# A change to a kernel

A Trainium2 kernel in Tile. Each change is traced through the code before it is run; then its result is given, and at the end why.

## The inputs

From the reference program:

~~~python
D_MODEL = 1024
BATCH = 1
SEQ = 1024
DEPTH = 1
EPS = 1e-6
CHUNK = 128
GM_GROUPS = 8
GM_GROUP_DIM = 64
GM_WIDTH = GM_GROUPS * GM_GROUP_DIM
WINDOW = 128
Q_HEADS = 8
KV_HEADS = 2
Q_PER_KV = Q_HEADS // KV_HEADS
HEAD_DIM = 64
ATTN_WIDTH = Q_HEADS * HEAD_DIM
KV_WIDTH = KV_HEADS * HEAD_DIM
REL_BUCKETS = 32
REL_MAX_EXACT = REL_BUCKETS // 2
REL_MAX_DIST = 128
N_GROUPS_MOE = 4
EXPERTS_PER_GROUP = 4
N_EXPERTS = N_GROUPS_MOE * EXPERTS_PER_GROUP
TOP_K = 2
EXPERT_FF = 512
MASK_VALUE = -1e30
SPLIT_SIZES = (GM_WIDTH, GM_WIDTH, ATTN_WIDTH, KV_WIDTH, KV_WIDTH, D_MODEL, D_MODEL)
SPLIT_POINTS = tuple(int(v) for v in np.cumsum(SPLIT_SIZES)[:-1])
IN_WIDTH = int(sum(SPLIT_SIZES))
kernel_name = "hybrid_gmlp_swa_sink_hiermoe_block"
_drawn_inputs = setup_inputs
def setup_inputs(seed: int = 0) -> dict:
    key = jax.random.key(seed)
    ks = jax.random.split(key, 20)
    f32 = jnp.float32
    nrm = lambda k, shape, scale: jax.random.normal(k, shape, f32) * scale
    L = DEPTH
    return {
        "x": jax.random.normal(ks[0], (BATCH, SEQ, D_MODEL), f32),
        "attn_norm_g": 1.0 + nrm(ks[1], (L, D_MODEL), 0.02),
        "w_in": nrm(ks[2], (L, D_MODEL, IN_WIDTH), D_MODEL ** -0.5),
        "gm_v_norm_g": 1.0 + nrm(ks[3], (L, GM_WIDTH), 0.02),
        "gm_w_spatial": nrm(ks[4], (L, GM_GROUPS, CHUNK, CHUNK), CHUNK ** -0.5),
        "gm_b_spatial": 1.0 + nrm(ks[5], (L, GM_GROUPS, CHUNK), 0.02),
        "attn_sinks": nrm(ks[6], (L, Q_HEADS), 0.5),
        "rel_bias": nrm(ks[7], (REL_BUCKETS, Q_HEADS), 0.5),
        "w_proj_a": nrm(ks[8], (L, GM_WIDTH, D_MODEL), GM_WIDTH ** -0.5),
        "w_proj_b": nrm(ks[9], (L, ATTN_WIDTH, D_MODEL), ATTN_WIDTH ** -0.5),
        "w_out": nrm(ks[10], (L, D_MODEL, D_MODEL), D_MODEL ** -0.5),
        "ffn_norm_g": 1.0 + nrm(ks[11], (L, D_MODEL), 0.02),
        "router_group_w": nrm(ks[12], (L, D_MODEL, N_GROUPS_MOE), D_MODEL ** -0.5),
        "router_group_b": nrm(ks[13], (L, N_GROUPS_MOE), 0.01),
        "router_expert_w": nrm(ks[14], (L, N_GROUPS_MOE, D_MODEL, EXPERTS_PER_GROUP), D_MODEL ** -0.5),
        "router_expert_b": nrm(ks[15], (L, N_GROUPS_MOE, EXPERTS_PER_GROUP), 0.01),
        "expert_w_gate": nrm(ks[16], (L, N_EXPERTS, D_MODEL, EXPERT_FF), D_MODEL ** -0.5),
        "expert_w_up": nrm(ks[17], (L, N_EXPERTS, D_MODEL, EXPERT_FF), D_MODEL ** -0.5),
        "expert_w_down": nrm(ks[18], (L, N_EXPERTS, EXPERT_FF, D_MODEL), EXPERT_FF ** -0.5),
        "final_norm_g": 1.0 + nrm(ks[19], (D_MODEL,), 0.02),
    }
def setup_inputs(seed=0):
    import zlib
    import numpy as np
    out = dict(_drawn_inputs(seed))
    spreads = {}
    factors = {'attn_norm_g': 2.819,
     'gm_v_norm_g': 25.859,
     'gm_b_spatial': 14.624,
     'attn_sinks': 49.842,
     'router_group_b': 42.664,
     'router_expert_b': 64.0,
     'final_norm_g': 8.038,
     'ffn_norm_g': 8.0}
    for name, (base, spread) in spreads.items():
        noise = np.random.default_rng([zlib.crc32(name.encode()), seed]).standard_normal(out[name].shape)
        drawn = base * np.exp(spread * noise) if base else spread * noise
        out[name] = __import__('jax').numpy.asarray(drawn.astype(out[name].dtype))
    for name, factor in factors.items():
        out[name] = (out[name] * factor).astype(out[name].dtype)
    return out
~~~

## The kernel

This version passes the check below. Parts that the changes do not touch are left out, as marked.

~~~python
# ... lines 1 to 3 stand in the diff
import concourse.tile as tile
from concourse import mybir
from concourse._compat import with_exitstack
from concourse.masks import make_identity
F32 = mybir.dt.float32
F32R = mybir.dt.float32r
BF16 = mybir.dt.bfloat16
I32 = mybir.dt.int32
AF = mybir.ActivationFunctionType
ALU = mybir.AluOpType
AX = mybir.AxisListType
PSUM = bass.MemoryType.PSUM
DRAM = bass.MemoryType.DRAM
P = 128
H = P // 2
S = 1024
D = 1024
KT = D // P
NT = S // P
HT = 4
HS = HT * P
NH = 8
HD = 64
GM = 512
NG = 8
NE = 16
NGRP = 4
FF = 512
FK = FF // P
EPS = 1e-6
NEG = -1e30
CAP = S
XW = D + 8
# ... lines 37 to 58 stand in the diff
LOAD_AFTER = {
    **{g: (g + 9,) for g in range(4)}, 4: (15, 16), 5: (17, 18, 19), 6: (13,), 7: (), 8: (14,),
    **{g: (g + 11,) for g in range(9, 13)}, 13: (), 14: (),
}
RSQRT_SEED = float(0x5F3759DF) - 2.0**31 - 13 / 27 * 2.0**23
def dram_ap(ap, offset, dims):
    return bass.AP(tensor=ap.tensor, offset=ap.offset + offset, ap=dims)
@with_exitstack
def kernel_body(
    ctx: ExitStack,
    tc: tile.TileContext,
    x: bass.AP,
    attn_norm_g: bass.AP,
    w_in: bass.AP,
    gm_v_norm_g: bass.AP,
# ... lines 74 to 94 left out
):
# ... lines 96 to 107 left out
    h_d = dram.tile([S, D], F32, name="h_d")
    bias_1 = dram.tile([NH, 384], F32, name="bias_1")
    bias_d = dram.tile([NH, P, 384], F32, name="bias_d")
    const = ctx.enter_context(tc.tile_pool(name="const", bufs=1))
    small = ctx.enter_context(tc.tile_pool(name="small", bufs=2))
# ... lines 113 to 115 left out
    slots = ctx.enter_context(tc.tile_pool(name="slots", bufs=12))
    ps = ctx.enter_context(tc.tile_pool(name="ps", bufs=1, space=PSUM))
# ... lines 118 to 133 left out
        return slots.tile(shape, dt, tag="s8", name=name)
# ... lines 135 to 140 left out
    ident = const.tile([P, P], F32, name="ident")
    make_identity(nc, ident)
    def split_hi_lo(hi, lo, src, scale=None):
        if scale is None:
            nc.scalar.activation(hi, src, AF.Copy)
            return nc.vector.tensor_tensor(lo, src, hi, ALU.subtract)
        nc.scalar.activation(hi, src, AF.Copy, scale=scale)
        return nc.vector.scalar_tensor_tensor(lo, src, scale, hi, ALU.mult, ALU.subtract)
# ... lines 149 to 164 left out
    def keep_warm(bank, n):
        warm = bank("ps_warm")
        for _ in range(n):
            nc.tensor.transpose(warm[:, 0:P], ident, ident)
# ... lines 169 to 188 left out
    def first_row(p):
        if p == len(first_rows_of):
            first_rows_of.append(
                nc.values_load(
                    base_i[0:1, p : p + 1], engines=[mybir.EngineType.SP],
                    min_val=0, max_val=(NE - 1) * CAP,
# ... lines 195 to 197 left out
    class Granules:
# ... lines 199 to 201 left out
        def srcs(self, g):
            p, k = divmod(g, 12)
            if k < KT:
                rows = bass.ds(first_row(p) + k * P, P)
                return [(lambda r: r[:, 0:FF], wg[rows, :]), (lambda r: r[:, FF : 2 * FF], wu[rows, :])]
            return [(lambda r: r, wd[bass.ds(first_row(p) // 2 + (k - KT) * P, P), :])]
        def load(self, g):
# ... lines 209 to 217 left out
            elif at == "early":
                raw = early[0][:, 1, :]
# ... lines 220 to 234 left out
        def high(self, g):
            while len(self.split_tiles) <= g:
                self.take(len(self.split_tiles))
            scale = {"scale": g2T[:, g % 12 : g % 12 + 1]} if g % 12 < KT else {}
            nc.scalar.activation(self.split_tiles[g][:, 0, :], self.raw[g], AF.Copy, **scale)
# ... lines 240 to 247 left out
        def fill(self, g):
            self.high(g)
            self.low(g)
        def load_others(self, g):
            for more in LOAD_AFTER.get(g, (g + 9,)):
                self.load(more)
        def split(self, g):
            self.fill(g)
            self.load_others(g)
    granules = Granules()
    early = []
# ... lines 259 to 278 left out
    def setup_consts(nat):
        rows = (NGRP + 1) * KT
        pt = ps_tp("ps_const")
        for e in range(4):
            nc.tensor.transpose(
                pt[:, e * rows : (e + 1) * rows],
                nat[:, 0:512].rearrange("r (p e) -> r e p", e=4)[:, e, :], ident[0:rows, 0:rows],
            )
        turned = pt[:, 4 * rows : 4 * rows + KT + NG]
        nc.tensor.transpose(turned, nat[0 : KT + NG, 512:640], ident[0 : KT + NG, 0 : KT + NG])
        nc.vector.tensor_copy(g2T, turned[:, 0:KT])
        nc.vector.tensor_copy(bsT, turned[:, KT : KT + NG])
        by_e = pt[:, 0 : 4 * rows].rearrange("p (e x) -> p e x", x=rows)
# ... lines 292 to 314 left out
    ebase = misc[:, 16:32]
# ... lines 316 to 322 left out
    moe = None
    own = islot = cnt_i = dup_i = dup2_i = start_i = base_i = most_i = rank_at = None
    with ExitStack() as dctx:
# ... lines 326 to 350 left out
        def setup_ws(hf):
            wsT = slot8([P, 2, NG, P], F32R, f"wsT_{hf}")
            for hh in range(2):
# ... lines 354 to 362 left out
                for g in range(4):
                    nc.tensor.transpose(pt[:, g * P : (g + 1) * P], w[:, g, :], ident)
                sl = slice(4 * hh, 4 * hh + 4)
# ... lines 366 to 412 left out
        def normed_rows(hf):
# ... lines 414 to 421 left out
            def rstd_steps(i):
                n = n0 + i
                xns[i] = tmp4([P, D], F32, f"xn_{n}")
                ssq = small.tile([P, 1], F32, tag="ssq", name=f"n1_{n}_ssq")
                nc.scalar.activation(xns[i], xts[i], AF.Square, accum_out=ssq)
                ms = small.tile([P, 1], F32, tag="ms", name=f"n1_{n}_ms")
                yield nc.vector.tensor_scalar(ms, ssq, 1.0 / D, EPS, ALU.mult, ALU.add)
                rstds[i] = small.tile([P, 1], F32, tag="rstd", name=f"n1_{n}_rstd")
                yield from rsqrt_steps(rstds[i][:], ms[:], 1, f"n1_{n}")
            def scale(i, gB1):
                nc.vector.scalar_tensor_tensor(xns[i], xts[i], rstds[i], gB1, ALU.mult, ALU.mult)
            def transposed(i):
                for q in range(2):
                    pt = ps_tp(f"ps_x_{n0 + i}_{q}")
                    for k in range(4):
                        nc.tensor.transpose(
                            pt[:, k * P : (k + 1) * P], xns[i][:, (4 * q + k) * P : (4 * q + k + 1) * P], ident
                        )
                    sl = (slice(None), slice(None), slice(i * P, (i + 1) * P))
# ... lines 441 to 443 left out
            return xh, load, rstd_steps, scale, transposed
# ... lines 445 to 448 left out
        def gmlp_v(hf, xh, gmg):
            vln = [slot8([P, HT, GM], F32R, f"vln{i}_{hf}") for i in range(2)]
            accs, acts = {}, []
            def products(i, gs, j):
                t = slice(i * P, (i + 1) * P)
# ... lines 454 to 461 left out
            def normed(i):
# ... lines 463 to 473 left out
                split_hi_lo(vln[0][:, i, :], vln[1][:, i, :], gv, scale=rs[:, 0:1])
# ... lines 475 to 478 left out
        def first_input():
            with tc.manual_schedule(
                engines={
                    mybir.EngineType.SP, mybir.EngineType.Activation, mybir.EngineType.DVE,
                    mybir.EngineType.PE, mybir.EngineType.Pool,
                }
            ):
                keep_warm(ps_sc, WARM)
                xh, load, rstd_steps, scale, transposed = normed_rows(0)
# ... lines 488 to 493 left out
                scale(0, gB1)
# ... lines 495 to 502 left out
                scale(1, gB1)
# ... lines 504 to 511 left out
                scale(2, gB1)
# ... lines 513 to 516 left out
                for i in range(1, HT):
# ... lines 518 to 522 left out
                    if i == 1:
                        run(rstd_steps(3))
                        scale(3, gB1)
# ... lines 526 to 529 left out
        def second_input():
            xh, load, rstd_steps, scale, transposed = normed_rows(1)
            load(0)
            gB1 = load_gB(attn_norm_g[0], "gB1_1")
            for i in range(HT):
                run(rstd_steps(i))
                scale(i, gB1)
# ... lines 537 to 548 left out
        def half(hf, xh, vln, first):
            t0 = hf * HT
            halves = [slice(0, HD), slice(HD, P)]
            tiles = [slice(i * P, (i + 1) * P) for i in range(HT)]
# ... lines 553 to 557 left out
            raws, nat, of_bias = first or ({}, None, None)
            w = col_granule(f"k_{hf}", C_K, raws.get("k"))
# ... lines 560 to 571 left out
            w = col_granule(f"v_{hf}", C_VV, raws.get("v"))
# ... lines 573 to 576 left out
            def values():
                pt = ps_tp(f"ps_vt_{hf}")
                for i in range(HT):
                    nc.tensor.transpose(pt[:, i * P : (i + 1) * P], vT[:, i * P : (i + 1) * P], ident)
# ... lines 581 to 587 left out
            def queries(c, k):
                w, pc = gs[k // 2], slice(c * P, (c + 1) * P)
# ... lines 590 to 598 left out
            for c in range(4):
                for k in (KT - 2, KT - 1):
                    last = queries(c, k)
                for g in range(2):
                    lo = split_hi_lo(
                        qS[g][halves[g], c, :], qS[g][halves[1 - g], c, :], accs[c][halves[g]],
                        scale=HD ** -0.5,
# ... lines 606 to 613 left out
            for g2 in range(NG // 2):
                pp = ps_mm(f"ps_sv_{hf}_{g2}")
                for j in range(2):
                    g = 2 * g2 + j
                    dsl = slice(g * HD, (g + 1) * HD)
# ... lines 619 to 631 left out
            for i in range(HT):
# ... lines 633 to 641 left out
                for k in range(4):
                    nc.tensor.transpose(pt[:, k * P : (k + 1) * P], sv[:, i, k * P : (k + 1) * P], ident)
                sl = (slice(None), slice(None), tiles[i])
# ... lines 645 to 647 left out
            def attn_probs(i, g):
                n = t0 + i
# ... lines 650 to 656 left out
                for j in range(2):
# ... lines 658 to 662 left out
                    for c2 in range(2):
                        c = 2 * j + c2
                        h = 4 * g + c
                        nc.vector.tensor_tensor_reduce(
                            out=sc[:, c, 0:kw], in0=pp[:, c2 * 256 : c2 * 256 + kw],
                            in1=bias[:, h, b0 : b0 + kw], scale=-1.0, scalar=nsinks[:, h : h + 1],
                            op0=ALU.add, op1=ALU.min, accum_out=nm[:, c : c + 1],
                        )
                        nc.scalar.activation(
                            sc[:, c, 0:kw], sc[:, c, 0:kw], AF.Exp, bias=nm[:, c : c + 1], scale=-1.0,
# ... lines 673 to 685 left out
            def attn_values(i, g, sc):
                n = t0 + i
# ... lines 688 to 690 left out
                for kb in range(nk):
                    pt = ps_tp(f"ps_pt_{n}_{g}_{kb}")
                    for c in range(4):
                        nc.tensor.transpose(
                            pt[:, c * P : (c + 1) * P], sc[:, c, kb * P : (kb + 1) * P], ident
# ... lines 696 to 699 left out
                    for part in range(2):
                        nc.tensor.matmul(
                            pv, vt[:, vb, g, :], pT[:, part, :],
                            start=kb + part == 0, stop=kb == nk - 1 and part == 1,
# ... lines 704 to 709 left out
            def gate(br, j, c_gate):
# ... lines 711 to 714 left out
                return th, nc.scalar.activation(th, acc, AF.Tanh, scale=0.5)
            def proj(br, j, wp, srcT):
                acc = ps_mm(f"ps_p{br}{j}_{hf}")
                pc = slice((j % 2) * P, (j % 2 + 1) * P)
# ... lines 719 to 724 left out
            def wp_granule(br, j):
                cs = slice(j * P, (j + 2) * P)
# ... lines 727 to 753 left out
            for j in range(KT):
# ... lines 755 to 763 left out
                for i in range(HT):
                    split_hi_lo(ms[i][:, 0, j, :], ms[i][:, 1, j, :], dst[:, tiles[i]], scale=0.5)
            if hf == 1:
                nonlocal moe
                dctx.close()
                moe = ctx.enter_context(tc.tile_pool(name="moe", bufs=2))
# ... lines 770 to 772 left out
            for i in range(HT):
                nc.sync.dma_start(hs[i // 2][:, i % 2, :], x[(t0 + i) * P : (t0 + i + 1) * P, :])
            xh_next = None
            ssq = small.tile([P, 2, HT], F32, tag="ssq4", name=f"ssq4_{hf}")
            lg = small.tile([P, HT + 2, 20], F32, tag="lg", bufs=1, name=f"lg_{hf}")
            for nh in range(2):
                gs = row_granules(f"wo{nh}_{hf}_", w_out, nh * 512)
                if hf == 1 and nh == 0:
                    early.append(slot8([P, 2, D], F32, "early"))
                    for g in range(9):
                        granules.load(g)
                for i in range(HT):
                    acc = ps_mm(f"ps_o_{hf}_{nh}_{i}")
                    proj_rows(
                        acc, lambda k: ms[i][:, 0, k, :], lambda k: ms[i][:, 1, k, :], gs,
                    )
                    h = hs[i // 2][:, i % 2, nh * 512 : (nh + 1) * 512]
                    nc.vector.tensor_tensor(h, acc, h, ALU.add)
                    last = hf == 1 and nh == 1
                    if hf == 1:
                        for g in SPLIT_AT[nh][i]:
                            granules.split(g)
# ... lines 795 to 804 stand in the diff
                    routed = {i: i for i in range(HT)} if hf == 1 else {1: 0, 3: 2}
                    if nh == 0 or i not in routed:
                        nc.vector.tensor_copy(lg[:, (HT + i // 2) if nh else i, :], pl)
                    else:
                        first = routed[i]
                        steps = route(
                            t0 + first, [hs[t // 2][:, t % 2, :] for t in range(first, i + 1)],
                            ssq[:, :, first : i + 1], lg[:, first : i + 1, :],
                            lg[:, HT + first // 2, :], pl,
                        )
                        if last and i == HT - 2:
                            while next(steps) != t0 + first:
                                pass
                            waiting = steps
                        else:
                            both = [waiting, steps] if last and i == HT - 1 else [steps]
                            for _ in take_turns(*both):
                                pass
                if hf == 0 and nh == 0:
                    xh_next = second_input()
            return xh_next
        def setup_moe():
            nonlocal own, islot, cnt_i, dup_i, dup2_i, start_i, base_i, most_i, rank_at
            own = moe.tile([P, NE, 4], F32, tag="own", bufs=1, name="own")
            for e in range(2):
                nc.gpsimd.memset(own[:, e, :], 0.0)
                nc.gpsimd.memset(own[:, e, e : e + 1], 1.0)
            islot = moe.tile([P, P], BF16, tag="islot", bufs=1, name="islot")
            slot = moe.tile([P, 256], F32, tag="hid", name="slot")[:, 0:P].bitcast(I32)
            nc.gpsimd.iota(slot, pattern=[[1, P]], base=0, channel_multiplier=0)
            nc.vector.tensor_copy(islot, slot)
            ints = moe.tile([P, 6, NE], I32, tag="ints", bufs=1, name="ints")
# ... lines 837 to 848 stand in the diff
            for k in range(4):
                nc.tensor.matmul(
                    pl[:, 0:20], hT[:, k * P : (k + 1) * P], rw[:, 4 * nh + k, :],
                    start=(k == 0), stop=(k == 3),
                )
            return pl[:, 0:20]
        def small_tile(shape, tag, n):
            return small.tile([P, *shape], F32, tag=tag, name=f"{tag}_{n}")
        def take_turns(*chains):
            chains = list(chains)
            while chains:
                for c in list(chains):
                    if next(c, chains) is chains:
                        chains.remove(c)
                    else:
                        yield
        def first_max(mx, oh, vals, name):
            full = list(oh.shape)
            tag = "g" if name[0] == "g" else "e"
            wide = (slice(None),) * (len(full) - 1) + (None,)
            t = small.tile(full, F32, tag=f"ft_{tag}", name=f"ft_{name}")
            r = small.tile(full[:-1], F32, tag=f"fr_{tag}", name=f"fr_{name}")
            d = desc4[(slice(None),) + (None,) * (len(full) - 2) + (slice(None),)].to_broadcast(full)
            yield nc.vector.tensor_reduce(mx, vals, AX.X, ALU.max)
            yield nc.vector.tensor_tensor(t, vals, mx[wide].to_broadcast(full), ALU.is_ge)
            yield nc.vector.tensor_tensor(t, t, d, ALU.mult)
# ... lines 875 to 881 stand in the diff
                    xlate[k // 4][:, k % 4 * P : (k % 4 + 1) * P], rows[:, k * P : (k + 1) * P], oh,
                    start=first and k % 4 == 0, stop=stop and k % 4 == 3,
                )
        def route(n, hs, ssq, lg, lg_first, pl):
            T = len(hs)
            if n == LATE[0]:
                nc.gpsimd.dma_start(early[0][:, 0, :], xs_d[0:P, 0:D])
            for i, h in enumerate(hs):
                nc.scalar.dma_start(h_d[(n + i) * P : (n + i + 1) * P, :], h)
            ms = small_tile([T], "ms2", n)
            yield nc.vector.tensor_tensor(ms, ssq[:, 0, :], ssq[:, 1, :], ALU.add)
            yield nc.vector.tensor_scalar(ms, ms, 1.0 / D, EPS, ALU.mult, ALU.add)
# ... lines 894 to 901 stand in the diff
                rows.append(row)
                nc.scalar.activation(row[:, 0:D], h, AF.Copy, scale=r)
                if n + i in LATE:
                    oh = moe.tile([P, 256], F32, tag="hid", name=f"place_{n}")[:, 0:P]
                    late.append((row, oh))
                nc.gpsimd.tensor_copy(row[:, D + 4 : D + 5].bitcast(I32), ids[:, n + i : n + i + 1])
                nc.gpsimd.memset(row[:, D + 5 : XW], 0.0)
            if n == LATE[-1]:
                granules.high(10)
            l = small_tile([T, 20], "l", n)
            el, gl = small_tile([4 * T, 4], "el", n), small_tile([T, 4], "gl", n)
            elv = el[:].rearrange("p (t g) e -> p t (g e)", t=T)
            for i in range(T):
                r = rstd[:, i : i + 1]
# ... lines 916 to 918 left out
                else:
# ... lines 920 to 922 left out
                    a, b = pl, l[:, i, :]
                for dst, c in ((elv[:, i, :], slice(4, 20)), (gl[:, i, :], slice(0, 4))):
# ... lines 925 to 933 left out
            if n in LATE:
# ... lines 935 to 943 left out
                    gohw[:, :, None].to_broadcast([P, 4 * T, 4]), ALU.mult,
                )
            def ranks():
                yield nc.vector.scalar_tensor_tensor(el2, oh1, -3e38, el, ALU.mult, ALU.add)
                yield from first_max(v2, oh2, el2, f"b{n}")
                expert_onehot(1, oh2)
                yield
                nc.vector.tensor_tensor(eb, eoh[:, 0], eoh[:, 1], ALU.add)
                for i in range(T):
                    o = pr[:, i * NE : (i + 1) * NE]
                    nc.tensor.matmul(o, up_b, eb[:, i, :], start=True, stop=False)
                    if i == 1:
                        nc.tensor.matmul(o, ones_b, eb[:, 0, :], start=False, stop=False)
                    nc.tensor.matmul(o, ones_b, ecum, start=False, stop=True)
# ... lines 958 to 964 stand in the diff
                for i in range(T if n < NT - 1 else 0):
                    yield nc.vector.tensor_tensor(ecum, ecum, eb[:, i, :], ALU.add)
            def weights():
                yield nc.vector.tensor_tensor(
                    ge, gl, gm[:, :, None].to_broadcast([P, T, 4]), ALU.subtract
                )
                nc.scalar.activation(ge, ge, AF.Exp)
                if n == LATE[-1]:
                    granules.high(11)
                expert_onehot(0, oh1)
                yield
                yield nc.vector.tensor_tensor(dv, v2, v1, ALU.subtract)
                yield nc.vector.tensor_tensor(dv, dv, gohw, ALU.mult)
                yield nc.vector.tensor_reduce(
# ... lines 979 to 981 left out
                if n == LATE[-1]:
                    granules.high(12)
                yield nc.vector.tensor_reduce(gsum, ge, AX.X, ALU.add)
            yield from take_turns(ranks(), weights())
            yield n
            sf = small_tile([2, T], "sf", n)
            rk = small_tile([T, NE], "rk", n)
            sp, cw = (
                small.tile([P, 2, T, NE], F32, tag="sp", bufs=3, name=f"{name}_{n}") for name in ("sp", "cw")
            )
            si = small.tile([P, 2, T], I32, tag="si", name=f"si_{n}")
            def places():
                nc.vector.tensor_tensor(
                    rk, pr[:, 0 : T * NE].rearrange("p (t e) -> p t e", e=NE),
                    ebase[:, None, :].to_broadcast([P, T, NE]), ALU.add,
                )
                if n in LATE:
                    yield nc.vector.tensor_scalar(
# ... lines 1000 to 1006 stand in the diff
                yield nc.vector.tensor_copy(si, sf)
            def row_weights():
                yield nc.vector.scalar_tensor_tensor(w[:, 1], e2, 1.0, gsum, ALU.add, ALU.mult)
                yield nc.vector.reciprocal(w[:, 0], w[:, 1])
                yield nc.vector.tensor_tensor(w[:, 1], w[:, 0], e2, ALU.mult)
                for j in range(2):
                    yield nc.vector.tensor_tensor(
                        cw[:, j], eoh[:, j], w[:, j, :, None].to_broadcast([P, T, NE]), ALU.mult
                    )
                yield nc.vector.tensor_tensor(cw[:, 0], cw[:, 0], cw[:, 1], ALU.add)
                for i in range(T):
                    yield nc.vector.tensor_reduce(
                        rows[i][:, D : D + 4], cw[:, 0, i].rearrange("p (g e) -> p e g", e=4),
                        AX.X, ALU.add,
                    )
            yield from take_turns(places(), row_weights())
            for i in range(T):
                for j in range(2):
                    put = nc.gpsimd.indirect_dma_start(
                        out=xs_d[:],
                        out_offset=bass.IndirectOffsetOnAxis(ap=si[:, j, i : i + 1], axis=0),
                        in_=rows[i], in_offset=None,
# ... lines 1029 to 1044 left out
        late = []
        counts = []
        xlate = []
# ... lines 1048 to 1055 left out
    def order_experts():
# ... lines 1057 to 1066 left out
        nc.vector.scalar_tensor_tensor(key, cnt, float(NE * CAP), ebase, ALU.mult, ALU.subtract)
        for e in range(2):
            nc.vector.memset(key[:, e : e + 1], float((4 - e) * S * NE * CAP))
# ... lines 1070 to 1074 left out
            at = square_tile("at")
            nc.vector.tensor_tensor(at, inner(rank), outer(rank_at), ALU.is_equal)
            return at
        at = at_places()
        base = moe.tile([P, NE], F32, tag="base", bufs=1, name="base")
        nc.vector.tensor_tensor(big, at, inner(ebase), ALU.mult)
# ... lines 1081 to 1083 left out
        big, at = square_tile("big_2"), at_places()
# ... lines 1085 to 1087 left out
        most = row_tile([1], "rk", "most")
        nc.vector.tensor_reduce(most, cnt, AX.X, ALU.max)
        nc.vector.tensor_copy(most_i[:, 0:1], most)
# ... lines 1091 to 1093 left out
        place_tables(slice(2, NE), base)
        yield
    def place_tables(ps, base):
        n = ps.stop - ps.start
        cn = cnt[:, ps]
        st = small.tile([P, n], F32, tag="el2", name=f"st_{n}")
        nc.vector.tensor_scalar(st, cn, float(-P), 0.0, ALU.add, ALU.max)
        nc.vector.tensor_tensor(start_i[:, ps], st, base[:, ps], ALU.add)
        dup = small.tile([P, n], F32, tag="oh1", name=f"dup_{n}")
        nc.vector.tensor_scalar(dup, cn, float(P - 1), None, ALU.add)
        up = small.tile([P, n], I32, tag="oh2", name=f"up_{n}")
        nc.vector.tensor_copy(up, dup)
        nc.vector.tensor_scalar(up, up, 7, 7, ALU.logical_shift_right, ALU.logical_shift_left)
        nc.vector.tensor_tensor(dup, up, cn, ALU.subtract)
        for rows, to in ((iota_p, dup_i), (iota_h, dup2_i)):
            far = small.tile([P, n], F32, tag="oh2", name=f"far_{n}")
            nc.vector.tensor_scalar(far, dup, rows, float(NOWHERE), ALU.is_gt, ALU.mult)
            nc.vector.tensor_copy(to[:, ps], far)
    def load_x(src, name, xt=None, **kw):
        if xt is None:
            xt = moe.tile([P, XW], F32, tag="yt", bufs=1, name=f"xt_{name}")
        nc.sync.dma_start(xt, src, **kw)
        return xt
    def transpose_x(xt, name, first=4, meta_src=None, xT=None, pts=None):
# ... lines 1118 to 1125 left out
        for q in range(len(pts), 2):
            pt = ps_tp(f"ps_xT_{name}_{q}")
            for k in range(4):
                nc.tensor.transpose(
                    pt[:, k * P : (k + 1) * P], xt[:, (4 * q + k) * P : (4 * q + k + 1) * P], ident
# ... lines 1131 to 1133 left out
        pieces = [(0, first), (first, 4), (4, 8)] if first < 4 else [(0, 4), (4, 8)]
# ... lines 1135 to 1139 left out
    def gate_up_of(xT, e, accs):
        gu = [
            g[:].rearrange("p s (m f) -> p s m f", f=FF)
            for g in granules.split_tiles[12 * e : 12 * e + KT]
        ]
        def gate_up(f, k):
            fs = slice(f * 256, (f + 1) * 256)
# ... lines 1147 to 1152 left out
        xT, meta, e, dup, name, at=None, keep=False, bank=ps_mm, bank_T=ps_sc, accs=None, done=0
    ):
        at = at or (lambda step: None)
        dn = granules.split_tiles[12 * e + KT : 12 * e + 12]
# ... lines 1157 to 1164 left out
        def hidden_T(f, hid):
            pt = bank_T(f"ps_hT_{name}_{f}")
            for k in range(2):
                nc.tensor.transpose(pt[:, k * P : (k + 1) * P], hid[:, k * P : (k + 1) * P], ident)
            ks = slice(2 * f, 2 * f + 2)
# ... lines 1170 to 1177 left out
        for k in range(4, KT):
            gate_up(0, k)
            if k % 2:
                at(("f0", k))
# ... lines 1182 to 1184 left out
        at(("f1", 5))
# ... lines 1186 to 1190 left out
        nc.vector.tensor_tensor_reduce(
            out=parts, in0=meta[:, 0:4], in1=own[:, e, :], scale=1.0, scalar=0.0,
            op0=ALU.mult, op1=ALU.add, accum_out=cw,
        )
        at(("f1", 7))
        ys = [bank(f"ps_y_{name}_{nh}") for nh in range(2)]
        def down(k):
            order = [(nh, i) for nh in range(2) for i in range(3)]
            if k == 0:
                order.sort(key=lambda o: o[1] == 2)
            for nh, i in order:
                a, b = ((0, 0), (0, 1), (1, 0))[i]
                nc.tensor.matmul(
                    ys[nh], hT[:, a, k, :], dn[k][:, b, nh * 512 : (nh + 1) * 512],
# ... lines 1205 to 1217 left out
        yt = moe.tile([P, XW], F32, tag="yt", bufs=1, name=f"yt_{name}")[:, 0:D]
        nc.scalar.activation(yt[:, 0:512], ys[0], AF.Copy, scale=cw)
        nc.scalar.activation(yt[:, 512:D], ys[1], AF.Copy, scale=cw)
# ... lines 1221 to 1224 left out
        nc.gpsimd.indirect_dma_start(
            out=h_d[:], out_offset=bass.IndirectOffsetOnAxis(ap=idx, axis=0),
            in_=yt, in_offset=None, bounds_check=S - 1, oob_is_err=False, compute_op=ALU.add,
# ... lines 1228 to 1230 left out
    def count_of(e):
        return nc.values_load(cnt_i[0:1, e : e + 1], min_val=0, max_val=S)
    def last_rows(e, n):
        start = nc.values_load(
            start_i[0:1, e : e + 1], engines=[mybir.EngineType.SP],
            min_val=0, max_val=NE * CAP - P,
        )
        meta = moe.tile([P, 8], F32, tag="meta2", bufs=1, name=f"meta2_{e}")
        for part in (slice(0, H), slice(H, P)):
            nc.sync.dma_start(meta[part], xs_d[bass.ds(start + H, H), D:XW], cond=n > P)
# ... lines 1241 to 1245 left out
    def half_tile(xt, xT, meta, e, name, fill):
        w = granules.split_tiles[12 * e : 12 * e + 12]
        gu = [g[:].rearrange("p s (m f) -> p s m f", f=FF) for g in w[:KT]]
        dn = w[KT:]
        hi, lo = slice(0, H), slice(H, P)
        pt = ps_tp(f"ps_xT_{name}")
        for k in range(KT):
            nc.tensor.transpose(pt[:, k * H : (k + 1) * H], xt[lo, k * P : (k + 1) * P], ident[lo, lo])
        xT = xT[:, 0]
        ptk = pt[:].rearrange("p (k t) -> p k t", t=H)
        for ks in (slice(0, 2), slice(2, KT)):
# ... lines 1257 to 1260 left out
        nc.vector.tensor_tensor_reduce(
            out=parts, in0=meta[:, 0:4], in1=own[:, e, :], scale=1.0, scalar=0.0,
# ... lines 1263 to 1283 left out
        def hidden_T(f, hid):
            pt = ps_tp(f"ps_hT_{name}_{f}")[:, 0:P]
            for k in range(2):
                nc.tensor.transpose(
                    pt[:, k * H : (k + 1) * H], hid[:, k * P : (k + 1) * P], ident[hi, hi]
                )
            ks = slice(2 * f, 2 * f + 2)
            split_hi_lo(hT[:, ks, hi], hT[:, ks, lo], pt.rearrange("p (k t) -> p k t", t=H))
        def down(k):
            for nh in range(2):
                for b in range(2):
                    nc.tensor.matmul(
                        ys[nh], hT[:, k, :], dn[k][:, b, nh * 512 : (nh + 1) * 512],
# ... lines 1297 to 1307 left out
        ys = [ps_sc(f"ps_y_{name}_{nh}") for nh in range(2)]
# ... lines 1309 to 1312 left out
        yt = moe.tile([P, XW], F32, tag="yt", bufs=1, name=f"yt_{name}")[hi, 0:D]
        for nh in range(2):
            cs = slice(nh * 512, (nh + 1) * 512)
            low = tmp2(f"ylow_{name}_{nh}")[hi]
            nc.scalar.activation(low, ys[nh][lo], AF.Copy, scale=cw[lo])
            nc.vector.scalar_tensor_tensor(yt[:, cs], ys[nh][hi], cw[hi], low, ALU.mult, ALU.add)
        nc.gpsimd.indirect_dma_start(
            out=h_d[:], out_offset=bass.IndirectOffsetOnAxis(ap=idx[hi], axis=0),
            in_=yt, in_offset=None, bounds_check=S - 1, oob_is_err=False, compute_op=ALU.add,
        )
    def hint(label, stays):
        tc.mark_branch_hint_location(label, hint=stays, engines=[mybir.EngineType.PE])
    def last_tile(e, n, xlast, mlast, fill):
        banks = {"bank": ps_sc, "bank_T": ps_tp}
        xT = xT_last
        def beside(step):
            if step == ("f1", 7):
# ... lines 1330 to 1340 left out
    def middle_tile(own_p, base, start):
        name = "mid"
        xm = granules.raw[18]
        nc.sync.dma_start(xm, xs_d[bass.ds(start, P), 0:D])
        xT, meta = transpose_x(xm, name, meta_src=xs_d[bass.ds(start, P), D:XW], xT=xT_last)
        def weights(k):
            raw, w = granules.raw[19 + k % 5], granules.split_tiles[12 + k % 3]
# ... lines 1348 to 1355 left out
        for k in range(KT):
            w = weights(k)[:].rearrange("p s (m f) -> p s m f", f=FF)
            for f in range(2):
                fs = slice(f * 256, (f + 1) * 256)
# ... lines 1360 to 1364 left out
        for f in range(2):
# ... lines 1366 to 1369 left out
            for k in range(2):
                nc.tensor.transpose(pt[:, k * P : (k + 1) * P], hid[:, k * P : (k + 1) * P], ident)
            ks = slice(2 * f, 2 * f + 2)
# ... lines 1373 to 1377 left out
        nc.vector.tensor_tensor_reduce(
            out=parts, in0=meta[:, 0:4], in1=own_p, scale=1.0, scalar=0.0,
            op0=ALU.mult, op1=ALU.add, accum_out=cw,
        )
        ys = [ps_sc(f"ps_y_{name}_{nh}") for nh in range(2)]
        for k in range(FK):
            w = weights(KT + k)
            for nh in range(2):
                cs = slice(nh * 512, (nh + 1) * 512)
                mm3(ys[nh], hT[:, 0, k, :], hT[:, 1, k, :], w[:, 0, cs], w[:, 1, cs], k == 0, k == FK - 1)
        yt = moe.tile([P, XW], F32, tag="yt", bufs=1, name=f"yt_{name}")[:, 0:D]
        for nh in range(2):
            nc.scalar.activation(yt[:, nh * 512 : (nh + 1) * 512], ys[nh], AF.Copy, scale=cw)
        nc.gpsimd.indirect_dma_start(
            out=h_d[:], out_offset=bass.IndirectOffsetOnAxis(ap=meta[:, 4:5].bitcast(I32), axis=0),
            in_=yt, in_offset=None, bounds_check=S - 1, oob_is_err=False, compute_op=ALU.add,
        )
    def middle_tiles():
# ... lines 1396 to 1398 left out
        with tc.For_i(0, NE, 1) as p:
            p = nc.s_assert_within(p, 0, NE - 1, skip_runtime_bounds_check_because="0 <= p < NE")
            now = moe.tile([P, 8], F32, tag="meta", bufs=4, name="now")
            now_i = now[0:1, 0:2].bitcast(I32)
            nc.sync.dma_start(now_i, tables[:, bass.ds(p, 1)].rearrange("a b -> b a"))
            nc.sync.dma_start(now[:, 4:8], own[:, bass.ds(p, 1), :])
            n = nc.values_load(now_i[0:1, 0:1], min_val=0, max_val=S)
            with tc.If(n > 2 * P):
                base = nc.values_load(
                    now_i[0:1, 1:2], engines=[mybir.EngineType.SP], min_val=0, max_val=(NE - 1) * CAP
                )
                with tc.For_i(1, (n - 1) // P, 1) as j:
                    middle_tile(now[:, 4:8], base, nc.s_assert_within(
                        j * P + base, 0, NE * CAP - P,
                        skip_runtime_bounds_check_because="1 <= j < (n - 1) // P <= 7",
# ... lines 1414 to 1444 stand in the diff
            if k == 0:
                for g in first:
                    granules.split(g)
        last_tile(e, n, *lasts, fill)
        got = {}
        def ahead(step):
            if e == 0 and step == ORDER_AT:
# ... lines 1452 to 1467 stand in the diff
                else:
                    granules.low(g)
                    granules.load_others(g)
            if step == ("y", 2) and e + 2 < NE:
                got["next"] = first_rows(e + 2)
        expert_tile(xT, meta, e, None, f"{e}", ahead, accs=accs, done=2)
        n, *lasts = got["n"]
        xT, meta = got["x"]
        xnext = got.get("next")
    with tc.If(got["most"] > 2 * P, label="many"):
        middle_tiles()
    e = NE - 1
    junk = granules.split_tiles[12][:, 0, :]
    fgB = moe.tile([P, XW], F32, tag="yt", bufs=1, name="fgB")[:, 0:D]
    nc.sync.dma_start(fgB, final_norm_g.partition_broadcast(P))
    def token_rows(meta, dup, name, tag="raw"):
# ... lines 1484 to 1493 left out
        nc.gpsimd.indirect_dma_start(
            out=hr, out_offset=None, in_=h_d[:],
            in_offset=bass.IndirectOffsetOnAxis(ap=idx, axis=0),
            bounds_check=S - 1, oob_is_err=False,
        )
        return hr, idx
    def square(x, ssq):
        n = x.shape[-1]
        nc.scalar.activation(junk[:, 0:n], x, AF.Square, scale=D ** -0.5, accum_out=ssq)
    def rstd_steps(rstd, ms, n, name):
        yield nc.vector.tensor_scalar(ms, ms, EPS, None, ALU.add)
        yield from rsqrt_steps(rstd[:], ms, n, f"n3_{name}")
    def final_scale(row, rstd, g):
        nc.vector.scalar_tensor_tensor(row, row, rstd, g, ALU.mult, ALU.mult)
    def add_rows(ys, cw, rows, name, ghi=None):
        ssq = small.tile([P, 2], F32, tag="nm", name=f"ssqf_{name}")
        for nh in range(2):
            cs = slice(nh * 512, (nh + 1) * 512)
            nc.vector.scalar_tensor_tensor(rows[:, cs], ys[nh], cw, rows[:, cs], ALU.mult, ALU.add)
            square(rows[:, cs], ssq[:, nh : nh + 1])
        if ghi is not None:
            nc.vector.tensor_tensor(ghi, rows[:, 512:D], fgB[:, 512:D], ALU.mult)
        return ssq
    puts = []
    def put(rows, idx):
        p = nc.gpsimd.indirect_dma_start(
            out=out, out_offset=bass.IndirectOffsetOnAxis(ap=idx, axis=0),
            in_=rows, in_offset=None, bounds_check=S - 1, oob_is_err=False,
        )
        for before in puts:
            tc.declare_no_dep(p.ins, before.ins, reason="an expert has a token once")
        puts.append(p)
    def finish(ys, cw, rows, idx, name, also=()):
        ghi = tmp2(f"ghi_{name}")
        ssq = add_rows(ys, cw, rows, name, ghi)
# ... lines 1529 to 1531 left out
        nc.vector.scalar_tensor_tensor(ms, ssq[:, 0:1], EPS, ssq[:, 1:2], ALU.add, ALU.add)
        rstd = small.tile([P, 1], F32, tag="rstdf", name=f"rstdf_{name}")
        rsqrt(rstd[:], ms[:], 1, f"n3_{name}")
        nc.scalar.activation(rows[:, 512:D], ghi, AF.Copy, scale=rstd)
        final_scale(rows[:, 0:512], rstd, fgB[:, 0:512])
        put(rows, idx)
    rows, idx = token_rows(meta, None, f"{e}")
    hb = []
    for m in range(NT):
        h = xt_first[:, 0:D] if m == 6 else granules.raw[12 * NE - 9 + (8 if m == 7 else m)]
        nc.sync.dma_start(h, h_d[m * P : (m + 1) * P, :])
        hb.append(h)
    ssqs = [small.tile([P, 5 - g], F32, tag="ssq4", name=f"ssqf_{g}") for g in range(2)]
    def squares(m):
        square(hb[m], ssqs[m // 4][:, m % 4 : m % 4 + 1])
    def times_g(m):
        nc.vector.tensor_tensor(hb[m], hb[m], fgB, ALU.mult)
    def all_rows(ys, cw, rows, name):
        rstd = [small.tile([P, 5 - g], F32, tag="rstdf", name=f"rstdf_{name}{g}") for g in range(2)]
        steps = [rstd_steps(rstd[g], ssqs[g][:], 5 - g, f"{name}{g}") for g in range(2)]
        def scale(m):
            r = rstd[m // 4][:, m % 4 : m % 4 + 1]
            if m in EARLY_G:
                nc.scalar.activation(hb[m], hb[m], AF.Copy, scale=r)
# ... lines 1556 to 1598 stand in the diff
    ys, cw = expert_tile(xT, meta, e, None, f"{e}", early_squares, keep=True)
    with tc.If(n > P):
        xl, ml = transpose_x(lasts[0], f"{e}l", 1, xT=xT_last)
        pieces = all_rows(ys, cw, rows, f"{e}a")
        next(pieces)
        rows_l, idx_l = token_rows(ml, dup_i[:, e : e + 1], f"{e}l")
        def beside(step):
            if step in BESIDE:
                next(pieces)
        ys_l, cw_l = expert_tile(xl, ml, e, None, f"{e}l", beside, True, *other)
        finish(ys_l, cw_l, rows_l, idx_l, f"{e}l", [(rows, idx)])
    with tc.If(n <= P):
        for _ in all_rows(ys, cw, rows, f"{e}b"):
            pass
        put(rows, idx)
    region.close()
def _constants():
    import numpy as np
# ... lines 1617 to 1635 left out
_OUTS = [((1, 1024, 1024), 'float32')]
def kernel(**inputs):
    import numpy as _np
    import concourse.bacc as _bacc
    import concourse.tile as _tile
    from concourse import mybir as _mybir
    from concourse.bass_utils import run_bass_kernel_spmd as _run
# ... lines 1643 to 1655 left out
    got = tuple(r.results[0][f"out_{i}_dram"] for i in range(len(_OUTS)))
    return got[0]
~~~

## The check

Each version is built for the chip and then run in the instruction-level simulator with its race detector on. The run must end, and the outputs must be finite and agree with the reference within bounds. A version can fail by a data race, a semaphore race, a deadlock, NaN or inf, wrong values, a read of memory that it has not written, or a refusal by the build. The simulator fills memory that was never written with NaN and refuses most reads of bytes that still belong to an earlier tile. Tile gives a tile its slot at its first write; tiles of one tag take their slots in the order in which the code first writes them, while other ready work may be reordered; a deadlock over slots is found when the kernel is built.

## Change 1, to the kernel above

~~~diff
--- before.py
+++ after.py
@@ -1,3 +1,4 @@
+import functools
 import math
 from contextlib import ExitStack
 import concourse.bass as bass
@@ -37,22 +38,25 @@
 NOWHERE = 1 << 20
 C_U, C_V, C_Q, C_K, C_VV, C_GA, C_GB = 0, 512, 1024, 1536, 1664, 1792, 2816
 RSQRT_C2 = (2.0 ** (-26 / 27), 2.0 ** (-8 / 9), 2.0 ** (-2 / 3))
-LATE = (6, 7)
+LATE = (5, 6, 7)
 SPLIT_AT = ((0,), (1,), (2,), (3,)), ((4, 5), (6,), (8,), ())
 FIRST = 3
 AHEAD = {
-    ("k", 1): "h3 l3", ("k", 2): "h4 l4", ("k", 3): "h5 l5", ("f0", 5): "h6",
-    ("f1", 5): "l6 h7", ("f1", 7): "l7 h8 h9", ("y", 0): "l8 l9 h10", ("y", 1): "l10 h11", ("y", 2): "l11",
+    ("k", 1): "h3 l3", ("k", 2): "h4 l4", ("k", 3): "h5 l5", ("f0", 5): "h6 l6",
+    ("f1", 5): "h7 l7 h8", ("f1", 7): "l8 h9", ("y", 0): "l9 h10", ("y", 1): "l10 h11", ("y", 2): "l11",
 }
 AHEAD_0 = {
-    ("f1", 5): "h3 l3", ("f1", 7): "h4 l4 h5", ("y", 0): "l5 h6 l6 h7", ("y", 1): "l7 h8 l8",
+    ("f1", 5): "l0", ("f1", 7): "h3 l3", ("y", 0): "h4 l4",
+    ("y", 2): "h5 l5 h6 l6 h7 l7 h8 l8 h9 l9 h10 l10 h11 l11",
+}
+AHEAD_1 = {
+    ("f1", 5): "h0 l0 h1 l1", ("f1", 7): "h2 l2 h3 l3", ("y", 0): "h4 l4 h5 l5 h6 l6", ("y", 1): "h7 l7 h8 l8",
     ("y", 2): "h9 l9 h10 l10 h11 l11",
 }
-ORDER_AT = ("f1", 5)
-HINT_AT = {("f1", 5), ("y", 1)}
+ORDER_AT = ("y", 2)
 RANK_AT = [0, 1, 8, 9, 7, 10, 6, 11, 5, 12, 4, 13, 3, 14, 15, 2]
 WARM = 32
-BESIDE = {("k", 1), ("k", 2), ("k", 3), ("f0", 5), ("f1", 5), ("f1", 7), ("y", 0), ("y", 1)}
+BESIDE = {("f1", 5), ("f1", 7), ("y", 0), ("y", 1)}
 EARLY_G = (0, 1, 4, 5)
 RAW_FIRST = ("t4",) * 4 + ("raw", "raw", "yt", "hT", "early") + ("t4",) * 4 + ("yt", "early")
 RAW_NEXT = ("raw",) * 2 + ("t4",) * 4 + ("rawp",) * 3
@@ -795,10 +799,16 @@
                     if last and i == HT - 1:
                         region.enter_context(
                             tc.manual_schedule(
-                                engines={mybir.EngineType.DVE, mybir.EngineType.Activation}
+                                engines={
+                                    mybir.EngineType.DVE, mybir.EngineType.Activation, mybir.EngineType.PE
+                                }
                             )
                         )
-                    pl = logits(t0 + i, nh, h, ssq[:, nh, i : i + 1])
+                        place(*late[0], range(4), first=True)
+                        between = functools.partial(place, *late[0], range(4, KT), first=True)
+                    else:
+                        between = None
+                    pl = logits(t0 + i, nh, h, ssq[:, nh, i : i + 1], between)
                     if last and i == HT - 1:
                         granules.high(7)
                         granules.high(9)
@@ -837,12 +847,14 @@
             cnt_i, dup_i, dup2_i, start_i, base_i, most_i = (ints[:, i, :] for i in range(6))
             rank_at = moe.tile([P, NE], F32, tag="rank_at", bufs=1, name="rank_at")
             nc.sync.dma_start(rank_at, c_misc[32:48].partition_broadcast(P))
-        def logits(n, nh, h, ssq):
+        def logits(n, nh, h, ssq, between=None):
             junk = tmp2(f"junk_{n}_{nh}")
             nc.scalar.activation(junk, h, AF.Square, accum_out=ssq)
             pt = ps_tp(f"ps_h_{n}_{nh}")
             for k in range(4):
                 nc.tensor.transpose(pt[:, k * P : (k + 1) * P], h[:, k * P : (k + 1) * P], ident)
+            if between:
+                between()
             hT = tmp2(f"hT_{n}_{nh}")
             nc.scalar.activation(hT, pt, AF.Copy)
             pl = ps_sc(f"ps_l_{n}_{nh}")
@@ -875,7 +887,7 @@
             yield nc.vector.tensor_reduce(r, t, AX.X, ALU.max)
             yield nc.vector.tensor_tensor(oh, t, r[wide].to_broadcast(full), ALU.is_equal)
         def place(rows, oh, ks=range(KT), first=False, stop=False):
-            if first:
+            if first and not xlate:
                 xlate.extend(ps_mm(f"ps_late_{q}") for q in range(2))
             for k in ks:
                 nc.tensor.matmul(
@@ -894,8 +906,7 @@
             rstd = small_tile([T], "rstd2", n)
             yield from rsqrt_steps(rstd[:], ms[:], T, f"n2_{n}")
             if n == LATE[-1]:
-                place(*late[0], first=True)
-                place(early[0][:, 0, :], ident, range(4))
+                place(*late[1])
             rows = []
             for i, h in enumerate(hs):
                 row, r = tmp4([P, XW], F32, f"row_{n + i}"), rstd[:, i : i + 1]
@@ -958,7 +969,6 @@
                 if n == NT - 1:
                     nc.tensor.matmul(pc, ones_b, eb[:, 0, :], start=True, stop=False)
                     nc.tensor.matmul(pc, ones_b, ecum, start=False, stop=True)
-                    place(early[0][:, 0, :], ident, range(4, KT))
                 yield
                 if n in LATE:
                     yield nc.vector.tensor_tensor(mine, eoh[:, 0, 0, 0:1], eoh[:, 1, 0, 0:1], ALU.add)
@@ -1000,7 +1010,8 @@
                         oh, islot, rk[:, 0, 0:1], mine, ALU.is_equal, ALU.mult
                     )
                 if n == LATE[-1]:
-                    place(*late[-1], stop=True)
+                    place(*late[-1])
+                    place(early[0][:, 0, :], ident, stop=True)
                 for j in range(2):
                     yield nc.vector.tensor_tensor(sp[:, j], eoh[:, j], rk, ALU.mult)
                 yield nc.vector.tensor_reduce(sf, sp, AX.X, ALU.add)
@@ -1414,31 +1425,31 @@
                     ))
     region.enter_context(
         tc.manual_schedule(
-            engines={mybir.EngineType.PE, mybir.EngineType.SP, mybir.EngineType.Pool}
+            engines={mybir.EngineType.SP, mybir.EngineType.Pool}
         )
     )
     xt_first, xt_last = (tmp4([P, XW], F32, f"xt_{n}") for n in ("first", "last"))
     xT_last = slot8([P, 2, KT, P], F32R, "xT_last")
     n = count_of(0)
     hint("more0", n > P)
+    place_tables(slice(0, 2), ebase)
     xT, meta = transpose_x(None, "0", 2, xs_d[0:P, D:XW], pts=xlate)
-    place_tables(slice(0, 2), ebase)
     ordering = order_experts()
     next(ordering)
     granules.low(7)
     granules.load_others(7)
     xnext = first_rows(1)
     n, *lasts = last_rows(0, n)
-    for g in range(9, 15):
-        if g > 12:
-            granules.high(g)
+    for g in (13, 14):
+        granules.high(g)
+    for g in (9, 10, 11, 13, 14):
         granules.low(g)
         granules.load_others(g)
     nc.scalar.activation(one, one, AF.Silu)
     for e in range(NE - 1):
         accs = [ps_mm(f"ps_gu_{e}_{f}") for f in range(2)]
         gate_up = gate_up_of(xT, e, accs)
-        first = range(12 * e + 12, 12 * e + 12 + (FIRST if e else 0))
+        first = range(12 * e + 12, 12 * e + 12 + (FIRST if e > 1 else 0))
         def fill(k):
             gate_up(0, k)
             gate_up(1, k)
@@ -1452,16 +1463,15 @@
                 next(ordering)
             if step == ("k", 2):
                 got["n"] = last_rows(e + 1, count_of(e + 1))
-            if step == ("f0", 7) and e + 2 == NE:
-                got["most"] = nc.values_load(most_i[0:1, 0:1], min_val=0, max_val=S)
-            if step in HINT_AT:
+            if step == ("f1", 5):
                 if e + 2 < NE:
                     hint(f"more{e + 1}", got["n"][0] > P)
                 else:
+                    got["most"] = nc.values_load(most_i[0:1, 0:1], min_val=0, max_val=S)
                     hint("many", got["most"] > 2 * P)
             if step == ("y", 1):
                 got["x"] = transpose_x(xnext, f"{e + 1}", xT=xT)
-            for part in (AHEAD if e else AHEAD_0).get(step, "").split():
+            for part in (AHEAD_0, AHEAD_1, AHEAD)[min(e, 2)].get(step, "").split():
                 g = 12 * (e + 1) + int(part[1:])
                 if part[0] == "h":
                     granules.high(g)
@@ -1556,43 +1566,41 @@
             else:
                 final_scale(hb[m], r, fgB)
             nc.sync.dma_start(out[m * P : (m + 1) * P, :], hb[m])
+        squares(2)
+        squares(3)
         squares(4)
+        times_g(4)
         ssq = add_rows(ys, cw, rows, name)
         nc.vector.tensor_tensor(ssqs[0][:, 4:5], ssq[:, 0:1], ssq[:, 1:2], ALU.add)
-        squares(5)
-        squares(6)
-        yield
         for _ in steps[0]:
             pass
+        squares(5)
+        yield
+        squares(6)
+        scale(2)
+        yield
         squares(7)
-        yield
-        for m in range(4):
-            scale(m)
-        yield
-        times_g(4)
+        scale(0)
         times_g(5)
-        yield
-        final_scale(rows, rstd[0][:, 4:5], fgB)
         yield
         for _ in range(6):
             next(steps[1])
         yield
         for _ in steps[1]:
             pass
-        yield
+        scale(1)
+        scale(3)
         scale(4)
         scale(6)
-        yield
         scale(5)
         scale(7)
+        final_scale(rows, rstd[0][:, 4:5], fgB)
         yield
     def early_squares(step):
         if step == ("y", 1):
             squares(0)
             squares(1)
         elif step == ("y", 2):
-            squares(2)
-            squares(3)
             times_g(0)
             times_g(1)
     other = ps_sc, ps_tp
~~~

### Trace

1. The diff in order.
 - `import functools` is added.
 - `LATE` becomes (5, 6, 7). `AHEAD` and `AHEAD_0` move, `AHEAD_1` is new, `ORDER_AT` goes to ("y", 2), `HINT_AT` goes away, and `BESIDE` shrinks to four steps.
 - The first manual region also takes PE, and `late[0]` is placed around the transposes of tile 7 (two `ps_mm` banks).
 - `logits` gets `between`. `place` gets `not xlate`.
 - `route` places `late[1]`, then `late[-1]`, then the early rows (tags "hid", "t4", s8 tile `early`).
 - The second region drops PE. `place_tables` precedes `transpose_x`, and the first highs and lows are reordered.
 - `first` applies for e > 1. The load of `most` and the hints move. The pieces of `all_rows` are reordered.

2. Names. `functools.partial(place, *late[0], range(4, KT), first=True)` needs `late` filled. For hf == 1 `routed = {i: i}`, so T = 1. Route 5 runs to its end at i = 1, appending (row_5, place_5) and writing `oh` in `places()`. At i = 3, `late` holds rows 5 and 6, so `late[0]` is complete. `between` is set in both branches.

3. PSUM bits over xlate. Trip k=0: `start=first and k % 4 == 0` is true and bank 0's bits clear. k=1..3 have no start and write other 128-column ranges, where the bits are clear, so they overwrite. `between` handles k=4 (start on bank 1) and k=5..7. Could the second call with `first=True` allocate fresh banks? `if first and not xlate` closes that. Rows 6, 7 and the early rows then add, with bits set. The Trainium skill's PSUM page states exactly this add-or-overwrite rule. The last call has `stop=True` over all eight k. No other group may enter these banks while they are live, and they are separate tiles.

4. Are rows counted once? The early rows come from `xs_d[0:P, 0:D]`, issued at `n == LATE[0]`, now at the start of route 5. Tokens 0 to 4 have been put there by then; the puts of 5, 6 and 7 are emitted later and write the same DRAM tile, so Tile holds them for the read. One-hot placement supplies 5, 6 and 7: each token tile enters once. Unwritten rows were already read in the earlier version with tiles 6 and 7 absent. How `xs_d` is initialised is in left-out lines.

5. Tag "hid", pool `moe` with bufs=2, now three late tiles. place_5 and place_6 hold the slots; place_7 needs place_5 back. Its readers are the eight matmuls in and around `logits` of tile 7, emitted before route 7 writes place_7. No cycle.

6. Is `place(*late[1])` after oh_6 is written? `both = [waiting, steps]`: the first turn resumes route 6 past `yield n`, whose first yield in `places()` is the `oh` write. Route 7 only reaches the place after its ms and rsqrt yields. The write comes first.

7. Tag "t4". Granules 9 to 12 hold four slots before row_4. With two slots left for rows, row_6 takes row_4's slot and row_7 takes row_5's, which is free by then. The number of slots is in a left-out line, so this stays open.

8. PE in code order from tile 7 on. PE's queue: transposes for `ps_h_7`, with places before and between them and the logits, then `late[1]`, the `pr` matmuls, `late[2]`, early. Each waits on ACT or DVE instructions emitted earlier or, for the early rows, on their DMA. `xlate` takes `ps_mm` banks after the add that reads `ps_o_1_1_3` has been emitted. The second region's engines {SP, Pool} are disjoint from the first's three, so all five are covered.

9. Expert 0's coverage of granules 12 to 23. 12: high in `weights()`, low by "l0" at ("f1", 5). 13 and 14: high and low before the loop. 15 to 23: h3..h11 and l3..l11 are all in `AHEAD_0`. For e=1, `AHEAD_1` covers 0..8 and 9..11. For e=2, `first` gives 0..2 and `AHEAD` gives 3..11. In expert 1 `first` is `range(24, 24)`, empty, matching `AHEAD_1`. Nothing is missing.

10. Split-tile slots. `AHEAD` moves h8 from ("f1", 7) to ("f1", 5). The old schedule takes granule +15 at ("k", 1) and +18 at ("f0", 5), which fits a ring of 15: h8 (+20) then wants +5, last read by `gate_up(1, 5)`, which the hook's name puts just before it. The lines around the hook are left out. h9 wants +6 at ("f1", 7), already passed. The other moves in `AHEAD_0` and `AHEAD_1` take their tiles later than before.

11. Does a load need the ordering too early? In e=0 at ("f1", 7), "l3" is g = 15, so `load_others(15)` calls `load(24)`: `srcs` gives p = 2 and `first_row(2)` reads `base_i[0:1, 2:3]`. `next(ordering)` now comes only at ("y", 2). So `base_i` must be written before the generator's first yield. `next` is called once before the loop and once at `ORDER_AT`, and only the final yield is printed; another is hidden. `base` is reduced around lines 1081 to 1083, after which `big, at = square_tile("big_2"), at_places()` builds `at` again, as a break there would require. The printed lines do not show `base_i` as late, and they do not prove it early.

12. Other users of the ordering. `last_rows(1, ...)` at e=0 reads the `start_i` entry of `slice(0, 2)`, written by `place_tables` before the loop. Expert 2's counts are read at e=1 ("k", 2), after ("y", 2) of e=0. `first_rows(2)` at ("y", 2) follows `next(ordering)` in the hook. `most_i` is loaded at e=14 just before the "many" hint. All written in time.

13. The tail. Pieces of `all_rows`: five yields; `next(pieces)` once plus four `BESIDE` steps is five, so the final scales are emitted before `finish`. `ssqs[0]` columns 0, 1 come early, 2, 3 at the start, 4 from `ssq`, all before `steps[0]`. `ssqs[1]` columns 0..3: 4 at the start, 5, 6, 7 in pieces 1, 2, 3, before `steps[1]`. `times_g` of 0, 1, 4, 5 precedes each matching `scale`. `scale(2)` and `scale(0)` use a finished `rstd[0]`. `final_scale(rows, ...)` precedes `put(rows, idx)` in both branches.

14. Weighing. No printed line gives a fault. The riskiest new access is `first_row(2)` ahead of the second `next(ordering)` (a read of unwritten bytes if `base_i` is late), then row_5's longer life in "t4". The new PSUM accumulation is closed by `if first and not xlate` and `start=first and k % 4 == 0`. The forecast is a pass.

Verdict before the run: it passes the check (chance of passing: 75 in 100).

### Result

The version passed the check.

## Why change 1 passed

A near version deadlocked:

~~~text
DeadlockException: Deadlock detected!
Tile yt_0h_6215 (needed by I-6106, BassTileConditionalBlock from kernel.py::1342) is waiting for a slot of tag 'yt' of pool 'moe' (bufs=1); all of that tag's slots are held by raw_e13_5548.
If the tiles on a line above must be live at the same time, raise bufs= for their tag or give some of them another tag.
  line 1659, in kernel: with _tile.TileContext(nc) as tc:
~~~

From that version to this one:

~~~diff
--- before.py
+++ after.py
@@ -47,5 +47,5 @@
 }
 AHEAD_0 = {
-    ("f1", 5): "l0", ("f1", 7): "h1 l1", ("y", 0): "h2 l2", ("y", 1): "h3 l3 h4 l4",
+    ("f1", 5): "l0", ("f1", 7): "h3 l3", ("y", 0): "h4 l4",
     ("y", 2): "h5 l5 h6 l6 h7 l7 h8 l8 h9 l9 h10 l10 h11 l11",
 }
@@ -1441,5 +1441,7 @@
     xnext = first_rows(1)
     n, *lasts = last_rows(0, n)
-    for g in range(9, 12):
+    for g in (13, 14):
+        granules.high(g)
+    for g in (9, 10, 11, 13, 14):
         granules.low(g)
         granules.load_others(g)
~~~

The fragile place is the single slot of tag `yt` (pool `moe`, `bufs=1`). `RAW_FIRST` gives entry 13 to `"yt"`, so the raw weights of granule 13 share that slot with the `yt` tile of every expert in the loop. In the loop `last_tile(e, n, *lasts, fill)` is emitted before `expert_tile(...)`, whose `ahead` hook runs the `AHEAD_0` entries. Inside `last_tile` the half tile for expert 0 needs a `yt` tile (the call of `half_tile` is in left-out lines; the name `yt_0h` in the message points to it), so, with ACT and DVE kept in code order by the manual region, every reader of raw 13 must be emitted earlier. The passing version has them before the loop: `for g in (13, 14):` with `granules.high(g)`, then `for g in (9, 10, 11, 13, 14):` with `granules.low(g)`.

The near version stopped at `range(9, 12)` and left granule 13 to `"h1 l1"` at `("f1", 7)`, after expert 0's conditional block. Its message says that `yt_0h` in a `BassTileConditionalBlock` waits for tag `yt`, all slots held by `raw_e13`, read here as granule 13 (the line that builds the name is left out). The rule, that for a one-slot tag the holder's readers on an engine kept in code order by `manual_schedule` must be ahead of the next writer on that engine, or of the conditional block on that engine that holds the writer, comes from the code and this message. Tile found the cycle at build, so nothing reached a chip.

The trace in hindsight. The forecast was right. Step 9 came nearest: it places 13 and 14 "high and low before the loop", but checks only coverage. It never ties raw 13 to tag `yt` or to `last_tile`, so the real risk was not closed, and step 14 ranked other accesses as riskiest.

Recounts hold: five yields against one `next` plus four `BESIDE` steps, and `load(24)` from granule 15.

Steps 7 and 11 rested on left-out lines, and step 10 on a guessed ring of 15. The pass settles all three: the build found no slot deadlock in `t4` or in the split tiles, the simulator found no unwritten `base_i` read by `first_row(2)`, and the outputs agree with the reference, so no split tile was overwritten too early.

To carry over. When weight splits are moved across a conditional tile under `manual_schedule`, list which raw tiles borrow a one-slot tag that the block also writes, and check that all their readers are emitted before it.
